# A change to a kernel

A Trainium2 kernel in raw Bass. Each change is traced through the code before it is run; then its result is given, and at the end why.

## The inputs

From the reference program:

~~~python
D_MODEL = 1024
BATCH = 1
SEQ = 256
DEPTH = 2
GRID_W = 64
CTX_LEN = 256
MIX_WIDTH = D_MODEL
DA_WIDTH = MIX_WIDTH // 2
DA_HEADS = 4
DA_VDIM = DA_WIDTH // DA_HEADS
DA_HEAD_DIM = DA_VDIM // 2
SG_WIDTH = MIX_WIDTH - DA_WIDTH
SG_GROUPS = 4
SG_GROUP_DIM = SG_WIDTH // SG_GROUPS
CHUNK = 128
Q_BLOCK = 128
ROPE_BASE = 10000.0
D_FF = 2816
N_EXPERTS = 8
TOP_K = 2
D_EXPERT = 3584
N_DENSE = (DEPTH + 1) // 2
N_MOE = DEPTH // 2
EPS = 1e-6
IN_COLS = 3 * DA_WIDTH + 2 * SG_WIDTH
kernel_name = "hybrid_diffattn_sgu_moe_dit"
_drawn_inputs = setup_inputs
def setup_inputs(seed: int = 0) -> dict:
    key = jax.random.key(seed)
    ks = jax.random.split(key, 28)
    f32 = jnp.float32
    nrm = lambda k, shape, s: (jax.random.normal(k, shape, f32) * s)
    gain = lambda k, shape: 1.0 + 0.05 * jax.random.normal(k, shape, f32)
    D = D_MODEL
    return {
        "x": nrm(ks[0], (BATCH, SEQ, D), 1.0),
        "c": nrm(ks[1], (BATCH, D), 1.0),
        "ctx": nrm(ks[2], (BATCH, CTX_LEN, D), 1.0),
        "c_ctx": nrm(ks[3], (D,), 1.0),
        "ada_w": nrm(ks[4], (DEPTH, D, 6 * D), 0.5 * D ** -0.5),
        "ada_b": nrm(ks[5], (DEPTH, 6 * D), 0.02),
        "pre_mix_g": gain(ks[6], (DEPTH, D)),
        "post_mix_g": gain(ks[7], (DEPTH, D)),
        "pre_ffn_g": gain(ks[8], (DEPTH, D)),
        "post_ffn_g": gain(ks[9], (DEPTH, D)),
        "w_in": nrm(ks[10], (DEPTH, D, IN_COLS), D ** -0.5),
        "w_out": nrm(ks[11], (DEPTH, MIX_WIDTH, D), MIX_WIDTH ** -0.5),
        "lam_q1": nrm(ks[12], (DEPTH, DA_HEAD_DIM), 0.1),
        "lam_k1": nrm(ks[13], (DEPTH, DA_HEAD_DIM), 0.1),
        "lam_q2": nrm(ks[14], (DEPTH, DA_HEAD_DIM), 0.1),
        "lam_k2": nrm(ks[15], (DEPTH, DA_HEAD_DIM), 0.1),
        "subln_g": gain(ks[16], (DEPTH, DA_VDIM)),
        "sg_ln_g": gain(ks[17], (DEPTH, SG_WIDTH)),
        "sg_ln_b": nrm(ks[18], (DEPTH, SG_WIDTH), 0.02),
        "sg_w": nrm(ks[19], (DEPTH, SG_GROUPS, CHUNK, CHUNK), CHUNK ** -0.5),
        "sg_b": 1.0 + nrm(ks[20], (DEPTH, SG_GROUPS, CHUNK), 0.02),
        "ffn_w1": nrm(ks[21], (N_DENSE, D, D_FF), D ** -0.5),
        "ffn_w3": nrm(ks[22], (N_DENSE, D, D_FF), D ** -0.5),
        "ffn_w2": nrm(ks[23], (N_DENSE, D_FF, D), D_FF ** -0.5),
        "router_w": nrm(ks[24], (N_MOE, D, N_EXPERTS), D ** -0.5),
        "moe_w1": nrm(ks[25], (N_MOE, N_EXPERTS, D, D_EXPERT), D ** -0.5),
        "moe_w3": nrm(ks[26], (N_MOE, N_EXPERTS, D, D_EXPERT), D ** -0.5),
        "moe_w2": nrm(ks[27], (N_MOE, N_EXPERTS, D_EXPERT, D), D_EXPERT ** -0.5),
    }
def setup_inputs(seed=0):
    import zlib
    import numpy as np
    out = dict(_drawn_inputs(seed))
    spreads = {}
    factors = {'lam_k2': 2.872, 'subln_g': 12.689, 'sg_ln_g': 3.564, 'sg_ln_b': 50.725, 'sg_b': 26.969}
    for name, (base, spread) in spreads.items():
        noise = np.random.default_rng([zlib.crc32(name.encode()), seed]).standard_normal(out[name].shape)
        drawn = base * np.exp(spread * noise) if base else spread * noise
        out[name] = __import__('jax').numpy.asarray(drawn.astype(out[name].dtype))
    for name, factor in factors.items():
        out[name] = (out[name] * factor).astype(out[name].dtype)
    return out
~~~

## The kernel

This version passes the check below. Parts that the changes do not touch are left out, as marked.

~~~python
from contextlib import ExitStack
import math
import numpy as np
import concourse.bass as bass
from concourse import mybir
F32 = mybir.dt.float32
F32R = mybir.dt.float32r
I32 = mybir.dt.int32
U32 = mybir.dt.uint32
ALU = mybir.AluOpType
ACT = mybir.ActivationFunctionType
AX = mybir.AxisListType
P = 128
D = 1024
KD = D // P
NB = 4
NLAT = 2
HEADS = 4
HD = 64
DA = 512
SG = 512
IN = 2560
FF = 2816
NE = 8
DE = 3584
EPS = 1e-6
SCALE = HD ** -0.5
UW = 1024
RAW = 8
RAW_E = 12
ADA_SEQ = [(0, 0, q) for q in range(4)] + [(0, p, h) for p in (3, 4) for h in range(2)]
ADA_AT = {2: 4, 4: 5, 6: 6, 7: 7}
QUARTERS = ((0,), (1, 2), (3,), ())
PARTS = [(0, 2), (1, 0), (1, 1), (0, 5), (1, 3), (1, 4), (1, 2), (1, 5)]
GATES = [i for i, (_, p) in enumerate(PARTS) if p in (2, 5)]
# ... lines 36 to 42 stand in the diff
CAT = (4, 5, 6, 7, 0, 1, 2, 3)
IN_ORDER = (0, 1, 2, 4, 3)
ORDER = {0: (2, 3, 0, 1), 1: (0, 1)}
NORM_AT = {0: 9, 1: 5}
MIX_AT = {0: (10, 11, 13, 15), 1: (7, 8)}
GATE_AT = {0: (11, 12, 14, 16), 1: (8, 9)}
BANK_W, BANK_O, BANK_UG, BANK_MIX = 3, 2, 4, 5
BANK_ADA = BANK_MIX
SPL = 4
AHEAD = SPL - 1
ATS = 6
STEPS = DE // 512
UE = 12 * STEPS
CAP = NLAT * P
XIN_AT = 40
YOUT_AT = 20
C_ID, C_TRIU, C_ONES, C_IOTA, C_SELC, C_COS, C_SIN = 0, 128, 256, 384, 392, 394, 522
C_END = 650
def constants():
    c = np.zeros((P, C_END), np.float32)
    c[:, C_ID:C_ID + P] = np.eye(P)
    c[:, C_TRIU:C_TRIU + P] = np.triu(np.ones((P, P)))
    c[:, C_ONES:C_ONES + P] = 1
    c[:, C_IOTA:C_IOTA + NE] = np.arange(NE)
    for q in range(4):
        for r in range(2):
            c[32 * q + r, C_SELC + r] = 1
    half = HD // 2
    inv = (np.float32(10000.0) ** (-np.arange(0, half, 2, dtype=np.float32) / np.float32(half))).astype(np.float32)
    tok = np.arange(NLAT * P)
    row, col = (tok // HD).astype(np.float32), (tok % HD).astype(np.float32)
    ar, ac = row[:, None] * inv, col[:, None] * inv
    ang = np.concatenate([ar, ar, ac, ac], -1)
    sgn = np.concatenate([-np.ones(16), np.ones(16)] * 2).astype(np.float32)
    cos, sin = np.cos(ang).astype(np.float32), np.sin(ang).astype(np.float32) * sgn
    c[:, C_COS:C_COS + 128] = cos.reshape(NLAT, P, HD).transpose(1, 0, 2).reshape(P, 128)
    c[:, C_SIN:C_SIN + 128] = sin.reshape(NLAT, P, HD).transpose(1, 0, 2).reshape(P, 128)
    return c
def ada_slot(l, t):
    return ADA_AT.get(t) if l == 0 else None
def acc_row(i, r):
    return 1 if i == GATES[3] else min(r, streams(i) - 1)
def streams(i):
    return 2 if PARTS[i] in ((0, 2), (0, 5), (1, 0), (1, 1)) else 1
class Unit:
    def __init__(self, k, kind, n, src, shape):
        self.k, self.src, self.shape = k, src, shape
        self.split, self.acc = kind == "s", kind == "c"
        self.s = n if kind == "s" else None
        self.a = n if kind == "a" else None
        self.c = n if kind == "c" else None
def plan_units(ada_w, w_in, w_out, w1, w3, w2):
    units, at, step_end = [], {}, {}
    n = dict(s=0, a=0, c=0)
    def add(key, src, split, shape, kind=None):
        kind = kind or ("s" if split else "a")
        u = Unit(len(units), kind, n[kind], src, shape)
        n[kind] += 1
        units.append(u)
        at.setdefault(key, []).append(u)
    def acc(count):
        for _ in range(count):
            i, k = n["c"] // KD, n["c"] % KD
            l, p = PARTS[i]
            add(("acc", i), ada_w[l][P * k:P * (k + 1), D * p:D * (p + 1)].rearrange("(k p) n -> p k n", p=P), False, (1, UW), "c")
    def tall(w, k0, nk, c0, nc_):
        return w[k0 * P:(k0 + nk) * P, c0:c0 + nc_].rearrange("(k p) n -> p k n", p=P)
    def ada(n0, n1):
        for n in range(n0, n1):
            l, part, half = ADA_SEQ[n]
# ... lines 113 to 118 left out
    for l in range(2):
# ... lines 120 to 140 left out
        if l == 0:
            i = 0
            for g, (c0, gc) in enumerate(GROUPS):
                for c in range(c0, c0 + gc, 2):
                    for key, w in (("w1", w1), ("w3", w3)):
                        for h in range(2):
                            add((key, c), tall(w[0], 4 * h, 4, P * c, 2 * P), True, (4, 256))
                            acc(FFN_ACC.get(i, 0))
                            i += 1
                for n2 in range(2):
                    for c in range(c0, c0 + gc, 2):
                        add(("w2", g, n2), tall(w2[0], c, 2, 512 * n2, 512), True, (2, 512))
                        acc(FFN_ACC.get(i, 0))
# ... lines 154 to 156 left out
def program(nc, x, c, ctx, c_ctx, ada_w, ada_b, pre_mix_g, post_mix_g, pre_ffn_g, post_ffn_g, w_in, w_out,
# ... lines 158 to 162 left out
    with ExitStack() as stack:
# ... lines 164 to 181 left out
        X = end[0]
# ... lines 183 to 254 left out
        ps = stack.enter_context(nc.psum_tensor("ps", [P, 8, 512], F32))
# ... lines 256 to 263 left out
        dve_ch, act_ch = sem("dve_ch"), sem("act_ch")
        S = {}
# ... lines 266 to 295 left out
        first_units = {"mix0": at["in", 0, IN_ORDER[0]][0].s, "ffn0": at["w1", 0][0].s, "mix1": at["in", 1, IN_ORDER[0]][0].s}
# ... lines 297 to 321 left out
        def scores(l, t):
            first = 0 if t % 2 == 0 else 6
            return ps[:, first:first + 2, 0:512 if items[l][t][0] < NLAT else 256]
# ... lines 325 to 343 left out
        def _(sp):
# ... lines 345 to 372 left out
            def experts(turn):
# ... lines 374 to 384 left out
                def expert(e, first, last):
                    for i, (w, s, n) in enumerate(expert_units()):
                        if first and turn and i == 0:
                            take_x(0)
                        if i == XIN_AT and not last:
                            if first and not turn:
                                sp.wait_ge(sg("x sent"), 16 * 2 * NLAT)
                            take_x(e + 1)
                        if i == YOUT_AT and not first:
# ... lines 394 to 513 left out
        def _(pe):
# ... lines 515 to 567 left out
            def keep_warm(n, out):
                for i in range(n):
                    pe.matmul(out, ident, ident, start=True, stop=True)
            def turn_h(key, nb, ks=range(KD)):
                for b in range(nb):
                    if key == "ffn1":
                        keep_warm(12 if b else 6, ps[:, 7, P * b:P * b + P])
# ... lines 575 to 579 left out
            def turn_block(key, b):
                pe.wait_ge(sg("xn " + key), b + 1)
                if key == "mix1" and b >= 2:
                    pe.wait_ge(sg("hT32 mix1"), KD)
                for k in range(KD):
                    if key == "mix1" and b == 0 and k == 4:
# ... lines 586 to 589 left out
            def project_after_ffn():
                def part(jn, u, i, blocks):
                    h, lo = (view(t, u) for t in split_at(u.s))
                    for kk in range(2):
                        k = 2 * i + kk
                        for b in blocks:
                            if jn + b // 2 == 0 or (jn == 1 and b == 2):
                                pe.wait_ge(sg("hT mix1"), k + 1 if jn == 0 else KD + max(k + 1, 4))
# ... lines 598 to 600 left out
                turn_block("mix1", 0)
                turn_block("mix1", 1)
# ... lines 603 to 607 left out
                for i in range(2):
                    pe.wait_ge(lo_done, us[i].s + 1)
                    part(1, us[i], i, (0, 1))
                    if i == 0:
                        turn_block("mix1", 2)
                        turn_block("mix1", 3)
# ... lines 614 to 831 left out
                            acc_sum(FFN_SUM[12 * g + 2 * (c - c0)], 4)
                        for wi, key in enumerate(("w1", "w3")):
                            if c >= 2:
                                pe.wait_ge(sg(("silu", "gated up")[wi]), c)
                            for i, u in enumerate(at[key, c]):
                                pe.wait_ge(lo_done, u.s + 1)
                                h, lo = (view(t, u) for t in split_at(u.s))
                                for ci in range(2):
                                    for kk in range(4):
                                        k = 4 * i + kk
                                        if c + wi + ci == 0:
                                            pe.wait_ge(sg("hT ffn0"), KD + k + 1)
                                        m = mm3(ps[:, 2 * wi + ci, :], h[:, kk, P * ci:P * ci + P], lo[:, kk, P * ci:P * ci + P],
                                                hT_hi[:, k, :], hT_lo[:, k, :], k == 0, k == KD - 1)
                                m.then_inc(unit_used, 1)
                    for n2 in range(2):
                        us = at["w2", g, n2]
                        if n2 == 0 and 12 * g + 4 in FFN_SUM:
                            part = FFN_SUM[12 * g + 4]
                            if part in MODS:
                                pe.wait_ge(sg("silu"), c0 + gc)
                                acc_turn(part, 1)
                                pe.wait_ge(sg("arow"), len(ADA_SEQ) + MODS.index(part) + 1)
                            else:
                                pe.wait_ge(sg("gate row"), GATES.index(part) + 1)
                        if 12 * g + 2 * gc + n2 * len(us) in FFN_SUM:
                            pe.wait_ge(sg("silu"), c0 + gc)
                            acc_sum(FFN_SUM[12 * g + 2 * gc + n2 * len(us)], 0)
                        if n2 == 1 and 12 * g + 2 * gc in FFN_SUM:
                            acc_turn(FFN_SUM[12 * g + 2 * gc], 1)
                        def product(i, b):
                            h, lo = (view(t, us[i]) for t in split_at(us[i].s))
                            if i == 0 and 2 * g + n2 > 0:
                                pe.wait_ge(sg("y sum"), NB * (2 * g + n2 - 1) + b + 1)
                            for kk in range(2):
                                a = (c0 + 2 * i + kk) % ATS
                                m = mm3(ps[:, 4 + b, :], at_hi[:, a, P * b:P * b + P], at_lo[:, a, P * b:P * b + P],
                                        h[:, kk, :], lo[:, kk, :], i == 0 and kk == 0, i == len(us) - 1 and kk == 1)
                            if i == len(us) - 1 and b < NB - 1:
                                m.then_inc(sg("y part"), 1)
                            return m
                        if g == len(groups) - 1 and n2:
                            for b in range(NB):
                                for i, u in enumerate(us):
                                    if b == 0:
                                        pe.wait_ge(lo_done, u.s + 1)
                                    m = product(i, b)
                                    if b == NB - 1:
                                        m.then_inc(unit_used, 1)
                        else:
                            for i, u in enumerate(us):
                                pe.wait_ge(lo_done, u.s + 1)
                                pe.wait_ge(sg("AT"), c0 + 2 * i + 2)
                                for b in range(NB):
                                    m = product(i, b)
                                m.then_inc(unit_used, 1)
            def route():
                pe.wait_ge(sg("ws in"), 16 * 3)
                for k in range(KD):
                    pe.wait_ge(sg("hT32 ffn1"), k + 1)
                    m = pe.matmul(ps[0:NE, 0, 0:NLAT * P], rw[:, k, :], hT32_late[:, k, 0:NLAT * P], start=(k == 0), stop=(k == KD - 1))
                m.then_inc(sg("logits"), 1)
                for tb in range(NLAT):
                    if tb:
                        pe.wait_ge(sg("logits"), 2)
                        for half in range(NLAT):
                            m = pe.transpose(ps[:, half, 0:NE], by_expert[0:NE, half, :], ident[0:NE, 0:NE])
                        m.then_inc(sg("logits"), 1)
                    for k in range(KD):
                        m = pe.transpose(ps[:, 4 + 2 * tb + k // 4, P * (k % 4):P * (k % 4) + P], hT32_late[:, k, P * tb:P * tb + P], ident)
# ... lines 902 to 907 stand in the diff
                pe.matmul(ps[:, 2, 0:8], triu_r[:, :], mask_r[:, 0:8], start=True, stop=True).then_inc(sg("ranks"), 1)
# ... lines 909 to 914 stand in the diff
                    for tb in range(NLAT):
                        m = pe.matmul(ps[:, 4 + k // 4, P * (k % 4):P * (k % 4) + P], hrow[:, tb, P * k:P * k + P], perm[:, tb, :],
                                      start=(tb == 0), stop=(tb == NLAT - 1))
                    if k % 4 == 3:
                        m.then_inc(sg("gathered"), 1)
            def turn_last():
                pe.wait_ge(sg("flag set"), 1)
                pe.wait_ge(sg("perm"), 2 * NLAT)
                for tb in range(NLAT):
                    m = pe.transpose(ps[:, 6, P * tb:P * tb + P], perm_last[:, tb, :], ident)
                m.then_inc(sg("ranks"), 1)
            def last_rows():
                pe.wait_ge(sg("gap exp"), 2)
                for tb in range(NLAT):
                    for half in range(2):
                        if tb == 0 and half:
                            pe.wait_ge(sg("y copied"), NE)
                        pe.matmul(ps[:, 2 * tb + half, :], turned_last[:, tb, :], ysb[:, 512 * half:512 * half + 512],
                                  start=True, stop=True).then_inc(sg("last rows"), 1)
            def gather(count):
                pe.wait_ge(sg("xe in"), count)
                for k in range(KD):
                    m = pe.transpose(ps[:, 2 + k // 4, P * (k % 4):P * (k % 4) + P], xe[:, P * k:P * k + P], ident)
                    if k % 4 == 3:
                        m.then_inc(sg("gathered"), 1)
            def experts(turn):
                base = NS0 + turn * NE * UE
                if turn:
                    gather(16 * NE * turn)
                else:
                    gather_first()
                def expert(e, first, last):
                    def took(s):
                        return e * UE + (base + s + 1)
                    def up(s, w):
                        for n in range(4):
                            i = (end_w1, end_w3)[w](s) - 3 + n
                            pe.wait_ge(lo_done, took(i))
                            if s + w == 0 and n % 2 == 0:
                                pe.wait_ge(sg("he"), e * 2 + (2 * NE * turn + 1 + n // 2))
                            for kk in range(2):
                                k = 2 * n + kk
                                r = [t[:, (base + i) % SPL, 512 * kk:512 * kk + 512] for t in (w_hi, w_lo)]
                                m = mm3(ps[:, 2 * (s % 2) + w, :], he_hi[:, k, :], he_lo[:, k, :], *r, k == 0, k == KD - 1)
                            m.then_inc(unit_used, 1)
                    def turn_a(s):
                        pe.wait_ge(sg("ae32"), e * STEPS + (STEPS * NE * turn + s + 1))
                        for j in range(4):
                            m = pe.transpose(ps[:, 4 + s % 2, P * j:P * j + P], ae32[:, s % 2, P * j:P * j + P], ident)
                        m.then_inc(sg("ae ps"), 1)
                    def down(s):
                        pe.wait_ge(sg("ae"), e * STEPS + (STEPS * NE * turn + s + 1))
                        for n in range(4):
                            if s == STEPS - 2 and n == 3:
                                turn_a(STEPS - 1)
                            i = end_w2(s) - 3 + n
                            pe.wait_ge(lo_done, took(i))
                            for n2 in range(2):
                                r = [t[:, (base + i) % SPL, 512 * n2:512 * n2 + 512] for t in (w_hi, w_lo)]
                                m = mm3(ps[:, 6 + n2, :], ae_hi[:, s % 2, P * n:P * n + P], ae_lo[:, s % 2, P * n:P * n + P],
                                        *r, s == 0 and n == 0, s == STEPS - 1 and n == 3)
                            m.then_inc(unit_used, 1)
                    for s in range(STEPS):
                        up(s, 0)
                        if s:
                            turn_a(s - 1)
                        up(s, 1)
                        if s == 0 and first and turn == 0:
                            turn_last()
                        if s == 1 and not (first and turn == 0):
# ... lines 985 to 999 left out
            for l in range(2):
# ... lines 1001 to 1003 left out
                if l == 0:
                    turn_block("ffn0", 2)
                    keep_warm(12, pair_at("ffn0", 1, 0)[:, P:2 * P])
# ... lines 1007 to 1018 left out
        def _(act):
# ... lines 1020 to 1097 left out
            def norm_after_ffn():
                first = first_units["mix1"]
# ... lines 1100 to 1102 left out
                pre_square("mix1", 1, 0, 0)
                pre_root("mix1", 0)
                pre_square("mix1", 1, 0, 1)
                pre_root("mix1", 1)
                ffn_square(1, 2)
                split_upto(first + 1)
                modulate_pair("mix1", 1, 0, 0, range(2))
                ffn_square(1, 3)
                modulate_pair("mix1", 1, 0, 0, (2, 3))
                post_root_pair(1)
                split_upto(first + 2)
                modulate_pair("mix1", 1, 0, 0, (4, 5))
                split_upto(first + 3)
                modulate_pair("mix1", 1, 0, 0, (6, 7))
                pre_square("mix1", 1, 0, 2)
                split_upto(first + 4)
                pre_root("mix1", 2)
                pre_square("mix1", 1, 0, 3)
                pre_root("mix1", 3)
                split_upto(first + 5)
                modulate_pair("mix1", 1, 0, 1, range(4))
                split_upto(first + 6)
                modulate_pair("mix1", 1, 0, 1, range(4, KD))
# ... lines 1126 to 1286 left out
            def experts(turn):
# ... lines 1288 to 1293 left out
                def expert(e, first, last):
                    done = [AHEAD + 1 if first and turn == 0 else 0]
# ... lines 1296 to 1300 left out
                    if not first:
# ... lines 1302 to 1358 left out
        def _(dve):
# ... lines 1360 to 1473 left out
                    a = mod_a[:, l, w, ks, :]
                    link(dve.tensor_tensor(a, new, col(part * KD), ALU.add))
                    ins = dve.scalar_tensor_tensor(out=a, in0=a, scalar=1.0, in1=col(48 + KD * w), op0=ALU.add, op1=ALU.mult)
                ins.then_inc(sg("ada fin"), 1)
            def pre_mean(key, b):
                dve.wait_ge(sg("ss " + key), b + 1)
                dve.tensor_scalar(st[:, 4 + b:5 + b], st[:, b:b + 1], 1.0 / D, EPS, ALU.mult, ALU.add).then_inc(sg("ms " + key), 1)
            def pre_scale(key, b):
                dve.wait_ge(sg("rt " + key), b + 1)
                link(dve.reciprocal(st[:, 12 + b:13 + b], st[:, 8 + b:9 + b]))
                dve.tensor_scalar(xn[:, b, :], xs[:, b, :], st[:, 12 + b:13 + b], None, ALU.mult).then_inc(sg("xn " + key), 1)
            def prenorm(key, nb, update):
                for t in range(nb + 2):
                    if t < nb:
                        update(t)
                    if 1 <= t <= nb:
                        pre_mean(key, t - 1)
                    if t >= 2:
                        pre_scale(key, t - 2)
            def split_h(key, ks):
                for k in ks:
                    dve.wait_ge(sg("hT32 " + key), k + 1)
                    link(dve.tensor_copy(hT_hi[:, k, :], hT32(key)[:, k, :]))
                    dve.tensor_tensor(hT_lo[:, k, :], hT32(key)[:, k, :], hT_hi[:, k, :].bitcast(F32), ALU.subtract)\
                        .then_inc(sg("hT " + key), 1)
            def split_pair(key, p, ks):
                o = slice(256 * p, 256 * p + 256)
                for k in ks:
                    dve.wait_ge(sg("hT32 " + key), KD * p + k + 1)
                    link(dve.tensor_copy(hT_hi[:, k, o], hT32(key)[:, k, o]))
                    dve.tensor_tensor(hT_lo[:, k, o], hT32(key)[:, k, o], hT_hi[:, k, o].bitcast(F32), ALU.subtract)\
                        .then_inc(sg("hT " + key), 1)
            def post_gates(key, half, which, dst, srcs, blocks):
                layer, n = int(key[-1]), len(srcs)
                dve.wait_ge(sg("gates in"), gates_in[gate_for[key]])
                for b in blocks:
                    dve.wait_ge(sg("ss " + key), half * n + b + 1)
                    o = slice(512 * half, 512 * half + 512)
                    dve.tensor_tensor(dst[:, b, o], srcs[b], gg[:, gate_at(layer, which, b // NLAT), o], ALU.mult)\
                        .then_inc(sg("z " + key), 1)
            def ffn_gates(half, blocks):
                post_gates("pf0", half, 1, y0, [y0[:, b, 512 * half:512 * half + 512] for b in range(NB)], blocks)
            def post_mean_pair(p):
                o, q = slice(20 + 2 * p, 22 + 2 * p), slice(16 + 2 * p, 18 + 2 * p)
                dve.wait_ge(sg("ss pf0"), NB + 2 * p + 2)
                link(dve.tensor_tensor(st[:, o], st[:, q], st[:, o], ALU.add))
                dve.tensor_scalar(st[:, o], st[:, o], 1.0 / D, EPS, ALU.mult, ALU.add).then_inc(sg("ms pf0"), 1)
            def post_root_pair(p):
                dve.wait_ge(sg("rt pf0"), p + 1)
                link(dve.reciprocal(st[:, 28 + 2 * p:30 + 2 * p], st[:, 24 + 2 * p:26 + 2 * p]))
                dve.wait_ge(sg("z pf0 context" if p else "z pf0"), 4)
            def ffn_add(g, n2, b):
                y = y0[:, b, 512 * n2:512 * n2 + 512]
                if b < NB - 1:
                    dve.wait_ge(sg("y part"), (NB - 1) * (2 * g + n2) + b + 1)
                else:
                    dve.wait_ge(unit_used, last_s(("w2", g, n2)) + 1)
                if g == 0:
                    dve.tensor_copy(y, ps[:, 4 + b, :]).then_inc(sg("y sum"), 1)
                else:
                    dve.wait_ge(sg("y sum"), NB * (2 * (g - 1) + n2) + b + 1)
                    dve.tensor_tensor(y, y, ps[:, 4 + b, :], ALU.add).then_inc(sg("y sum"), 1)
            def norm_after_ffn():
                first = first_units["mix1"]
                update = residual(y0, "x ffn")
                post_root_pair(0)
                last = len(groups) - 1
                update(0)
                update(1)
                pre_mean("mix1", 0)
# ... lines 1544 to 1551 stand in the diff
                post_mean_pair(1)
                split_pair("mix1", 0, (2, 3))
                split_upto(first + 2)
                split_pair("mix1", 0, (4, 5))
                split_upto(first + 3)
                split_pair("mix1", 0, (6, 7))
                post_root_pair(1)
                update(2)
                update(3)
                split_upto(first + 4)
                pre_mean("mix1", 2)
                pre_scale("mix1", 2)
                pre_mean("mix1", 3)
                pre_scale("mix1", 3)
                split_upto(first + 5)
                split_pair("mix1", 1, range(4))
                split_upto(first + 6)
                split_pair("mix1", 1, range(4, KD))
            def residual(src, done):
                def update(b):
                    dve.scalar_tensor_tensor(out=xs[:, b, :], in0=src[:, b, :], scalar=st[:, 28 + b:29 + b], in1=xs[:, b, :],
                                             op0=ALU.mult, op1=ALU.add).then_inc(sg(done), 1)
                    if done != "final x":
                        dve.wait_ge(sg(done), b + 1)
                return update
            def rope(l, b, t):
                cos = cst[:, C_COS + HD * b:C_COS + HD * b + HD].unsqueeze(1).to_broadcast([P, 8, HD])
                sin = cst[:, C_SIN + HD * b:C_SIN + HD * b + HD].rearrange("p (r f i) -> p r f i", r=2, f=2)
                src, tmp, turned = proj[:, b, DA * t:DA * t + DA], rtmp[:, 0:DA], rtmp[:, DA:2 * DA]
                pair = src.rearrange("p (h r f i) -> p h r f i", r=2, f=2, i=16)
                tv = tmp.rearrange("p (h r f i) -> p h r f i", r=2, f=2, i=16)
                dve.tensor_tensor(turned.rearrange("p (h d) -> p h d", d=HD), src.rearrange("p (h d) -> p h d", d=HD), cos, ALU.mult)
                for f in range(2):
                    link(dve.tensor_tensor(tv[:, :, :, f, :], pair[:, :, :, 1 - f, :],
                                           sin[:, :, f, :].unsqueeze(1).to_broadcast([P, 8, 2, 16]), ALU.mult))
                dve.tensor_tensor(src, turned, tmp, ALU.add).then_inc(sg("rope"), 1)
                dve.wait_ge(sg("rope"), 2 * NLAT * l + NLAT * t + b + 1)
            def spatial_stats(l, b):
                link(dve.bn_stats(st2[:, 104:110], proj[:, b, 4 * DA:5 * DA]))
                link(dve.bn_aggr(st[:, 48 + 2 * b:50 + 2 * b], st2[:, 104:110]))
            def spatial_root(l, nb):
                dve.tensor_scalar(st[:, 40:40 + nb], st[:, 49:49 + 2 * nb:2], EPS, None, ALU.add).then_inc(sg("ln ms"), 1)
            def project_in(l):
                for jn, j in enumerate(IN_ORDER[:2]):
                    for n, u in enumerate(at["in", l, j]):
                        split_upto(u.s + AHEAD)
                        if jn == 1 and n >= NLAT:
                            dve.wait_ge(sg("proj%d" % l), proj_n[l][0])
                            rope(l, n - NLAT, 0)
                split_upto(at["in", l, IN_ORDER[2]][3].s)
                dve.wait_ge(sg("proj%d" % l), proj_n[l][1])
                for b in range(NLAT):
                    rope(l, b, 1)
                split_upto(at["in", l, IN_ORDER[3]][3].s)
                if l == 0:
                    lambdas()
            def gate(l, i):
                b = out_blocks(l)[i]
                dve.wait_ge(sg("mixed"), NB * l + i + 1)
                dve.wait_ge(sg("proj%d" % l), proj_n[l][3] + i + 1)
                for g in range(4):
                    u = proj[:, b, 3 * DA + P * g:3 * DA + P * g + P]
                    ins = dve.scalar_tensor_tensor(out=u, in0=ps[:, BANK_MIX, P * g:P * g + P], scalar=pcol[:, l, 64 + g:65 + g],
                                                   in1=u, op0=ALU.add, op1=ALU.mult)
                ins.then_inc(sg("gated"), 1)
            def attend(l):
                its = items[l]
                n = len(its)
                nb = len(out_blocks(l))
                for t in range(n + LAG + 1):
# ... lines 1622 to 1724 left out
                            ffn_add(g, n2, b)
                            if ends and n2:
                                ffn_gates(1, (b,))
                        if ends and n2:
                            post_mean_pair(0)
                        elif ends:
                            ffn_gates(0, (0, 1))
            def route():
                lg, mx, idf = rs[:, 0:16], rs[:, 16:32], rs[:, 32:48]
                oh = rs[:, 48:80].rearrange("p (j t e) -> p j t e", j=2, t=NLAT)
                first_slot = rs[:, 96:112]
                dve.tensor_copy(triu_r[:, :], triu)
                dve.tensor_copy(ones_r[:, :], ones).then_inc(sg("route consts"), 1)
                link(dve.tensor_scalar(first_slot.rearrange("p (t e) -> p t e", e=NE), iota[:, 0:NE].unsqueeze(1).to_broadcast([P, NLAT, NE]),
                                       float(CAP), -1.0, ALU.mult, ALU.add))
                dve.wait_ge(sg("logits"), 1)
                dve.tensor_copy(by_expert[0:NE, :, :], ps[0:NE, 0, 0:NLAT * P].rearrange("e (t n) -> e t n", t=NLAT)).then_inc(sg("logits"), 1)
                dve.wait_ge(sg("logits"), 3)
                link(dve.tensor_copy(lg.rearrange("p (t e) -> p t e", e=NE), ps[:, 0:NLAT, 0:NE]))
                for tb in range(NLAT):
                    o = slice(8 * tb, 8 * tb + 8)
                    link(dve.max(mx[:, o], lg[:, o]))
                    link(dve.max_index(idx[:, tb, :], mx[:, o], lg[:, o]))
                link(dve.tensor_copy(idf, idx[:, :, :].rearrange("p t e -> p (t e)")))
                for tb in range(NLAT):
                    for j in range(2):
                        link(dve.tensor_scalar(oh[:, j, tb, :], iota[:, 0:8], idf[:, 8 * tb + j:8 * tb + j + 1], None, ALU.is_equal))
                    dve.tensor_tensor(rs[:, 80 + tb:81 + tb], mx[:, 8 * tb + 1:8 * tb + 2], mx[:, 8 * tb:8 * tb + 1], ALU.subtract)\
                        .then_inc(sg("gap"), 1)
                dve.tensor_tensor(mask_r[:, :], rs[:, 48:64], rs[:, 64:80], ALU.add).then_inc(sg("mask"), 1)
                dve.wait_ge(sg("ranks"), 1)
                rank0 = rs[:, 32:34]
                link(dve.tensor_tensor(rank0, ps[:, 2, 0:2 * NE:NE], mask_r[:, 0:2 * NE:NE].bitcast(F32), ALU.mult))
                for tb in range(NLAT):
                    dve.tensor_scalar(perm[:, tb, :], ps[:, 2, P:2 * P], rank0[:, tb:tb + 1], None, ALU.is_equal).then_inc(sg("perm"), 1)
                slot = rs[:, 112:128]
                link(dve.tensor_tensor(slot, ps[:, 2, 0:16], first_slot, ALU.add))
                chosen = rs[:, 0:32]
                link(dve.tensor_tensor(chosen.rearrange("p (j n) -> p j n", j=2), rs[:, 48:80].rearrange("p (j n) -> p j n", j=2),
                                       slot.unsqueeze(1).to_broadcast([P, 2, 16]), ALU.mult))
                link(dve.tensor_reduce(rs[:, 92:96], chosen.rearrange("p (n e) -> p n e", e=NE), AX.X, ALU.add))
                dve.tensor_copy(dest[:, :], rs[:, 92:96]).then_inc(sg("dest"), 1)
                dve.wait_ge(sg("ranks"), 2)
                link(dve.tensor_reduce(rs[:, 90:91], ps[:, 3, 0:8], AX.X, ALU.max))
                dve.tensor_copy(flag[:, :], rs[:, 90:91]).then_inc(sg("flag set"), 1)
                dve.wait_ge(sg("flag set"), 1)
            def token_gates():
                rank_last = rs[:, 34:36]
                link(dve.tensor_tensor(rank_last, ps[:, 2, NE - 1:2 * NE:NE], mask_r[:, NE - 1:2 * NE:NE].bitcast(F32), ALU.mult))
                for tb in range(NLAT):
                    dve.tensor_scalar(perm_last[:, tb, :], ps[:, 2, P:2 * P], rank_last[:, tb:tb + 1], None, ALU.is_equal)
                dve.wait_ge(sg("gap exp"), 1)
                link(dve.tensor_scalar(rs[:, 84:86], rs[:, 82:84], 1.0, None, ALU.add))
                link(dve.reciprocal(rs[:, 86:88], rs[:, 84:86]))
                link(dve.tensor_tensor(rs[:, 88:90], rs[:, 86:88], rs[:, 82:84], ALU.mult))
                once, part, others, last = rs[:, 36:37], rs[:, 0:4], rs[:, 4:8], rs[:, 8:10]
                link(dve.tensor_scalar(once, rs[:, 90:91], P + 0.5, None, ALU.is_le))
                link(dve.scalar_tensor_tensor(out=part, in0=rs[:, 48 + NE - 1:80:NE], scalar=once, in1=rs[:, 86:90], op0=ALU.mult, op1=ALU.mult))
                link(dve.tensor_tensor(last, part[:, 0:2], part[:, 2:4], ALU.add))
                for tb in range(NLAT):
                    dve.tensor_scalar(perm_last[:, tb, :], perm_last[:, tb, :], last[:, tb:tb + 1], None, ALU.mult).then_inc(sg("perm"), 1)
                link(dve.tensor_tensor(others, rs[:, 86:90], part, ALU.subtract))
            def split_he(n, bank=2):
                for half in range(2):
                    dve.wait_ge(sg("he hi"), n + (half + 1))
                    he = he_hi[:, 4 * half:4 * half + 4, :].bitcast(F32)
                    dve.tensor_tensor(he_lo[:, 4 * half:4 * half + 4, :], ps[:, bank + half, :].rearrange("p (k t) -> p k t", t=P), he,
                                      ALU.subtract).then_inc(sg("he"), 1)
            def experts(turn):
                base = turn * NE * UE
# ... lines 1795 to 1801 stand in the diff
                        for i in range(done[0], min(i1, UE - 1) + 1):
                            split_lo(NS0 + base + i, expert_raw(i), e * UE + (NS0 + base + i + 1))
                        done[0] = max(done[0], i1 + 1)
                    split_to(AHEAD)
                    def lo_a(s):
                        dve.wait_ge(sg("ae hi"), e * STEPS + (STEPS * NE * turn + s + 1))
                        dve.tensor_tensor(ae_lo[:, s % 2, :], ps[:, 4 + s % 2, :], ae_hi[:, s % 2, :].bitcast(F32), ALU.subtract)\
# ... lines 1809 to 1814 stand in the diff
                        dve.wait_ge(sg("silu e"), e * STEPS + (STEPS * NE * turn + s + 1))
                        dve.wait_ge(unit_used, e * UE + (NS0 + base + end_w3(s) + 1))
                        dve.tensor_tensor(ae32[:, s % 2, :], sge[:, s % 2, :], ps[:, 2 * (s % 2) + 1, :], ALU.mult)\
                            .then_inc(sg("ae32"), 1)
                        if s == 0 and first and turn == 0:
                            dve.wait_ge(sg("ranks"), 3)
                            dve.tensor_copy(turned_last[:, :, :], ps[:, 6, 0:NLAT * P].rearrange("p (t n) -> p t n", t=NLAT))
                        if s:
                            split_to(end_w2(s - 1) + AHEAD - (s == STEPS - 1))
                    lo_a(STEPS - 1)
                    split_to(UE - 1)
                    if not last:
                        split_he(e * 2 + (2 * NE * turn + 2))
                expert(0, True, False)
                if turn == 0:
                    busiest.append(dve.value_load(flag[0:1, 0:1], min_val=0, max_val=NLAT * P))
                with dve.Fori(1, NE - 1) as e:
                    expert(e, False, False)
                expert(NE - 1, False, True)
            prenorm("mix0", NB, lambda b: None)
            for c in range(4):
                ada_copy(c, ADA)
                ada_finish(c, ADA)
                if c == 0:
                    take(at["in", 0, IN_ORDER[0]][c].k + 1)
                split_h("mix0", (2 * c, 2 * c + 1))
                if c:
                    take(at["in", 0, IN_ORDER[0]][c].k + 1)
            for l in range(2):
                nb = len(out_blocks(l))
                project_in(l)
                attend(l)
                split_cat(l, nb, range(4, KD))
                split_upto(last_s(("out", l, 1)))
                key = "pm%d" % l
                post_gates(key, 0, 0, zmix, [ps[:, 2 * b, :] for b in out_blocks(l)], out_blocks(l))
                for b in out_blocks(l):
                    dve.wait_ge(sg("ss " + key), nb + b + 1)
                    link(dve.tensor_tensor(st[:, 20 + b:21 + b], st[:, 16 + b:17 + b], st[:, 20 + b:21 + b], ALU.add))
                    dve.tensor_scalar(st[:, 20 + b:21 + b], st[:, 20 + b:21 + b], 1.0 / D, EPS, ALU.mult, ALU.add)\
                        .then_inc(sg("ms " + key), 1)
                    dve.tensor_tensor(zmix[:, b, 512:1024], ps[:, 2 * b + 1, :], gg[:, gate_at(l, 0, b // NLAT), 512:1024], ALU.mult)\
                        .then_inc(sg("z " + key), 1)
                    dve.wait_ge(sg("rt " + key), b + 1)
                    link(dve.reciprocal(st[:, 28 + b:29 + b], st[:, 24 + b:25 + b]))
                    dve.wait_ge(sg("z " + key), nb + b + 1)
                    if l == 0:
                        dve.wait_ge(s_x, 16 * 2 * NB)
                    residual(zmix, "x mix%d" % l)(b)
                    if l == 0 and b >= 2:
                        split_pair("ffn0", 0, (0, 1) if b == 2 else (4, 5))
                    pre_mean("ffn%d" % l, b)
                    if l == 0 and b == 2:
                        split_pair("ffn0", 0, (2,))
                    pre_scale("ffn%d" % l, b)
                    if l == 0 and b == 2:
                        split_upto(first_units["ffn0"])
                        split_pair("ffn0", 0, (3,))
                if l == 0:
                    split_pair("ffn0", 0, (6, 7))
                    for k in range(KD):
                        split_pair("ffn0", 1, (k,))
                        if k in (3, 5, 7):
                            split_upto(first_units["ffn0"] + k // 2)
                    ffn()
                    norm_after_ffn()
            for i in range(2):
                split_lo(NS0 + i, expert_raw(i), NS0 + i + 1)
            route()
            split_lo(NS0 + 2, expert_raw(2), NS0 + 3)
# ... lines 1885 to 1947 left out
~~~

## The check

Each version is built for the chip and then run in the instruction-level simulator with its race detector on. The run must end, and the outputs must be finite and agree with the reference within bounds. A version can fail by a data race, a semaphore race, a deadlock, NaN or inf, wrong values, a read of memory that it has not written, or a refusal by the build. The simulator fills memory that was never written with NaN and refuses most reads of bytes that still belong to an earlier tile.

## Change 1, to the kernel above

~~~diff
--- before.py
+++ after.py
@@ -36,7 +36,7 @@
 MODS = [i for i in range(len(PARTS)) if i not in GATES]
 FFN_SUM = {16: 1, 28: 2, 40: 3, 52: 4, 60: 5}
 GROUPS = ((0, 4), (4, 4), (8, 4), (12, 4), (16, 6))
-FFN_ACC = {**{i: 1 for i in (*range(4, 12), *range(20, 28), *range(32, 40))}, **{i: 2 for i in (*range(44, 48), *range(56, 60))}}
+FFN_ACC = {**{i: 1 for i in (*range(4, 12), *range(20, 28), *range(32, 40), *range(44, 52))}, **{i: 2 for i in range(56, 60)}}
 GATE_STEP = 0
 LAST_GATE_STEP = 3
 LAG = 2
@@ -902,6 +902,7 @@
                     m.then_inc(sg("hT ps ffn1"), 1)
                 pe.wait_ge(sg("route consts"), 1)
                 pe.matmul(ps[:, 2, P:2 * P], ones_r[:, :], triu_r[:, :], start=True, stop=True)
+                keep_warm(7, ps[:, 3, 2 * P:3 * P])
                 pe.wait_ge(sg("mask"), 1)
                 pe.matmul(ps[:, 2, 8:16], ones_r[:, :], mask_r[:, 0:8], start=True, stop=False)
                 pe.matmul(ps[:, 2, 8:16], triu_r[:, :], mask_r[:, 8:16], start=False, stop=True)
@@ -909,6 +910,7 @@
                 pe.matmul(ps[:, 3, 0:8], ones_r[:, :], mask_r[:, 0:8], start=True, stop=False)
                 pe.matmul(ps[:, 3, 0:8], ones_r[:, :], mask_r[:, 8:16], start=False, stop=True).then_inc(sg("ranks"), 1)
             def gather_first():
+                keep_warm(3, ps[:, 0, 2 * P:3 * P])
                 pe.wait_ge(sg("hrow"), NLAT)
                 pe.wait_ge(sg("perm"), NLAT)
                 for k in range(KD):
@@ -1544,8 +1546,8 @@
                 ffn_add(last, 1, 2)
                 pre_scale("mix1", 0)
                 pre_mean("mix1", 1)
+                pre_scale("mix1", 1)
                 split_upto(first + 1)
-                pre_scale("mix1", 1)
                 ffn_add(last, 1, 3)
                 part_columns(FFN_SUM[12 * last + 2 * groups[last][1]], 1)
                 split_pair("mix1", 0, (0, 1))
@@ -1795,7 +1797,6 @@
                 split_he(2 * NE * turn, 2 if turn else 4)
                 if turn == 0:
                     split_lo(NS0 + AHEAD, expert_raw(AHEAD), NS0 + AHEAD + 1)
-                    token_gates()
                 def expert(e, first, last):
                     done = [AHEAD + 1 if first and turn == 0 else 0]
                     def split_to(i1):
@@ -1809,6 +1810,8 @@
                             .then_inc(sg("ae"), 1)
                     for s in range(STEPS):
                         split_to(end_w1(s) + AHEAD)
+                        if s == 0 and first and turn == 0:
+                            token_gates()
                         if s:
                             lo_a(s - 1)
                         split_to(end_w3(s) + AHEAD)
~~~

### Trace

1. Hunks in order.
   - `FFN_ACC`: the accumulation units that sat doubly after units 44..47 now sit singly after 44..51.
   - `route` on PE: seven `keep_warm` matmuls into `ps[:, 3, 256:384]`.
   - `gather_first`: three into `ps[:, 0, 256:384]`.
   - `norm_after_ffn` on DVE: `pre_scale("mix1", 1)` moves above `split_upto(first + 1)`; it touches `st`, `xn[:, 1, :]`, semaphores `rt mix1` and `xn mix1`.
   - `experts` on DVE: `token_gates()` moves into `expert`, at s == 0 of the first expert of turn 0, after `split_to(end_w1(s) + AHEAD)`; it touches `rs`, `perm_last`, `perm`, `gap exp` and PSUM bank 2.

2. `FFN_ACC` count. Before: 8 + 8 + 8 + 4·2 + 4·2 = 40. After: 8 + 8 + 8 + 8 + 4·2 = 40. Five parts of KD = 8 each, so `acc(count)` still ends on a part boundary.

3. Does part 4 finish before its sum? Groups 0..3 hold 12 units each (0..47); group 4 has 12 w1/w3 units, 48..59, then six w2 units. The eight units of part 4 follow 44..51. Its sum is key 52 = 12·4 + 2·(18 − 16), issued at c = 18 before unit 52. Part 2 follows 20..27 and is summed at 28, and part 3 follows 32..39 and is summed at 40: the same zero gap, at the same kind of place (c − c0 = 2). Part 5 still begins after 56, four units past that sum, as part 3 begins at 32 after 28. The accumulating engine's code is left out; in the plan, no acc unit of part 4 comes after a unit that needs its sum.

4. Bank 3 in `route`. Could a reader be active there? The last printed reader is the DVE product for `zmix` from `ps[:, 2 * b + 1, :]`, b = 1. PE has passed `pe.wait_ge(sg("hT32 ffn1"), k + 1)` up to 8, which needs block 1 normalised, after that product. DVE next reads bank 3 at `ps[:, 3, 0:8]`, behind `ranks` 2, incremented by a later PE matmul. The Trainium skill's PSUM page says matmuls complete in program order, so the warm matmuls are finished by then. That page also says a `first_mm` clears the bank's bits; the following group at columns 0:8 opens with `start=True`, and no group is open in bank 3 meanwhile. The DVE reads of `ps[:, 0:NLAT, 0:NE]` are banks 0 and 1, not 3.

5. Bank 0 in `gather_first`. DVE reads bank 0 for `by_expert` and `lg`. Both precede the increment of `mask`, and PE waited `mask` 1 in `route`. The next writer is `up(0, 0)` with `k == 0` as start, on PE itself. DVE is meanwhile in banks 2 and 3, then 4 and 5. The operand `ident` is [128, 128] and the output 128 columns of F32, the form already issued into bank 7. Closed.

6. Moved `pre_scale`. It waits `rt mix1` ≥ 2. ACT runs `pre_square` and `pre_root` for blocks 0 and 1 ahead of `ffn_square(1, 2)` and its own `split_upto(first + 1)`. Their inputs are `update(1)` and `pre_mean("mix1", 1)`, both earlier on DVE. So ACT does not need DVE's split to raise `rt` to 2. PE's `turn_block("mix1", 1)` waits `xn mix1` 2, which simply comes earlier. No cycle appears.

7. `token_gates`: deadlock question. `done` starts at 4 and end_w1(0) = 3, so `split_to(6)` splits units 4, 5, 6 once PE has used units 0, 1, 2. `up(0, 0)` needs only units 0..3 and `he`, supplied before: `split_he` and `split_lo(NS0 + AHEAD, ...)` precede. Unit 7 is split after `token_gates`, and `up(0, 1)` needs it; apart from its own links, `token_gates` itself waits only on `gap exp` 1, whose DVE input `gap` was raised in `route`. PE's `turn_last`, which waits `perm` 4, stands after `up(0, 1)`, so PE does not block the splits.

8. Is bank 2 intact when read late? `up(0, ·)` writes banks 0 and 1. The first rewrite is `up(1, 0)` into bank 2, after `turn_last` has waited `perm` 2·NLAT = 4; the last two increments follow both PSUM reads in DVE order, with links and the `gap exp` wait between. The first expert's `he` in turn 0 uses banks 4 and 5. Ordered.

9. Later readers. `turned_last` waits `ranks` 3, later on the same DVE stream. `rs[:, 90:91]`, the one-hots and `mask_r` were written in `route`. The splits do not name `rs`. ACT's silu for s = 0 could already overlap `token_gates` before, since units 0..3 were split ahead of it. The call is in the unrolled `expert(0, True, False)` only, so `Fori` does not repeat it. The readers of `others` are left out.

10. Weighing: no fault found in the printed lines. The riskiest access is the later bank 2 read, closed by `pe.wait_ge(sg("perm"), 2 * NLAT)` before `up(1, 0)`. The forecast is a pass, with the hidden accumulation code as the remaining doubt.

Verdict before the run: it passes the check (chance of passing: 87 in 100).

### Result

The version passed the check.

## Why change 1 passed

A near version failed with a data race:

~~~text
PsumBankConflict: PSUM bank conflict (core 0): DVE READ(ps) and the earlier PE WRITE(ps) both use PSUM bank 3, partitions 0-31, and nothing orders them: the earlier instruction is PE instruction #3395 and engine DVE is only synchronized with PE instructions through #3392.
Prior Instruction I-6605 :  PE Matmult out=[dt.float32@ps_set+1792:[[4096, 128], [1, 128]]] in=[dt.float32@cst_56_set:[[650, 128], [1, 128]], dt.float32@cst_56_set:[[650, 128], [1, 128]]] start_tensor_calc=True stop_tensor_calc=True tile_size=(128, 128) tile_position=(0, 0) 
[cut]
~~~

From that version to this one:

~~~diff
--- before.py
+++ after.py
@@ -911,5 +911,5 @@
                 pe.matmul(ps[:, 3, 0:8], ones_r[:, :], mask_r[:, 8:16], start=False, stop=True).then_inc(sg("ranks"), 1)
             def gather_first():
-                keep_warm(3, ps[:, 3, 2 * P:3 * P])
+                keep_warm(3, ps[:, 0, 2 * P:3 * P])
                 pe.wait_ge(sg("hrow"), NLAT)
                 pe.wait_ge(sg("perm"), NLAT)
~~~

The weakest place is the three warm matmuls at the head of `gather_first`. They come next after the bank 3 matmul that ends in `.then_inc(sg("ranks"), 1)`, with no wait between in the printed lines; the lines that call `route` and `experts` on PE are left out. DVE waits `ranks` 2 and then reads `ps[:, 3, 0:8]`, so that increment covers nothing PE issues afterwards.

The line that keeps it right is `keep_warm(3, ps[:, 0, 2 * P:3 * P])`. Bank 0's DVE reads, for `by_expert` and `lg`, come before the increment of `mask`, which PE has awaited in `route`.

The near version differs only in naming bank 3 there. Its message gives `ps_set+1792` = 3 · 512 + 256, and PE #3395 with DVE synchronized through #3392: three matmuls past the awaited one, which fits the third warm matmul. The DVE read is likely the one of `ps[:, 3, 0:8]`; the cut message does not name it. The columns are disjoint, but the rule goes by bank and quadrant, as both the message and the Trainium skill's PSUM page say.

The seven warm matmuls in `route` may use bank 3 because they precede the `ranks` increment, and matmuls complete in program order.

The trace in hindsight. The forecast was right. Step 5 decided it: bank 0's reads precede `mask`, and DVE is then in banks 2 and 3. Step 4 rightly separated the seven earlier matmuls, which the second `ranks` increment covers. 

Step 3 rested on left-out accumulation code. Step 7's end_w1(0) = 3 and unit 7 as the last that `up(0, 1)` needs rest on `end_w1` and `end_w3`, which are not printed. Step 9's statement that the splits do not name `rs` rests on `split_lo`, which is not printed either. Step 4 names only the last printed reader of bank 3, and step 9 leaves the readers of `others` open. The pass settles these doubts for the simulator only; the chip was not run.

To carry over. When filler matmuls are added after a matmul whose semaphore releases a VectorE PSUM read, and PE has not waited for something that follows that read, check that their output shares no bank and quadrant with the read; disjoint columns do not help, and the earlier increment does not cover them.
